# A change to a kernel

A Trainium2 kernel in raw Bass. Each change is traced through the code before it is run; then its result is given, and at the end why.

## The inputs

From the reference program:

~~~python
D_MODEL = 1024
BATCH = 1
SEQ = 256
DEPTH = 2
F32 = jnp.float32
RMS_EPS = 1e-6
NEG = -1e30
N_ATTN_HEADS = 8
ATTN_HEAD_DIM = 64
ATTN_WIDTH = N_ATTN_HEADS * ATTN_HEAD_DIM
REL_BUCKETS = 32
REL_MAX_DIST = 1024
SSD_HEADS = 24
SSD_HEAD_DIM = 64
SSD_INNER = SSD_HEADS * SSD_HEAD_DIM
SSD_GROUPS = 4
SSD_STATE = 128
SSD_CONV = 4
SSD_CHUNK = 128
SSD_XBC = SSD_INNER + 2 * SSD_GROUPS * SSD_STATE
SWA_KV_HEADS = 2
SWA_WINDOW = 128
SWA_BLOCK = 128
GDN_HEADS = 12
GDN_HEAD_DIM = 128
GDN_INNER = GDN_HEADS * GDN_HEAD_DIM
GDN_CONV = 4
GDN_CHUNK = 64
MOBA_BLOCK = 256
MOBA_TOPK = 3
MOBA_QBLOCK = 128
FFN_DIM = 2816
FFN_CONV = 3
MIX_WIDTH = SSD_INNER + ATTN_WIDTH
AB_SIZES = (SSD_INNER, SSD_XBC, SSD_HEADS, ATTN_WIDTH, SWA_KV_HEADS * ATTN_HEAD_DIM, SWA_KV_HEADS * ATTN_HEAD_DIM)
AB_COLS = sum(AB_SIZES)
AB_SPLITS = tuple(int(v) for v in np.cumsum(AB_SIZES)[:-1])
CD_COLS = sum(CD_SIZES)
CD_SPLITS = tuple(int(v) for v in np.cumsum(CD_SIZES)[:-1])
~~~

The reference program's inputs, by name, type and shape:

~~~text
x: float32 [1, 256, 1024]
c: float32 [1, 1024]
rel_bias: float32 [32, 8]
norm_w: float32 [2, 4, 1024]
ada_w: float32 [2, 1024, 6144]
ada_b: float32 [2, 6144]
ab_w_in: float32 [1, 1024, 4888]
ab_w_out: float32 [1, 2048, 1024]
ssd_conv_w: float32 [1, 4, 2560]
ssd_conv_b: float32 [1, 2560]
ssd_dt_bias: float32 [1, 24]
ssd_a_log: float32 [1, 24]
ssd_d: float32 [1, 24]
ssd_norm_w: float32 [1, 1536]
swa_sinks: float32 [1, 8]
cd_w_in: float32 [1, 1024, 7704]
cd_w_out: float32 [1, 2048, 1024]
gdn_conv_w: float32 [1, 4, 4608]
gdn_dt_bias: float32 [1, 12]
gdn_a_log: float32 [1, 12]
gdn_norm_w: float32 [1, 128]
ffn_w_up: float32 [2, 1024, 5632]
ffn_conv_w: float32 [2, 3, 5632]
ffn_conv_b: float32 [2, 5632]
ffn_w_down: float32 [2, 2816, 1024]
~~~

## The kernel

This version passes the check below. Parts that the changes do not touch are left out, as marked.

~~~python
from contextlib import ExitStack
import numpy as np
import concourse.bass as bass
from concourse import mybir
F32 = mybir.dt.float32
F32R = mybir.dt.float32r
ACT = mybir.ActivationFunctionType
ALU = mybir.AluOpType
AX = mybir.AxisListType
ds = bass.ds
P = 128
D_MODEL, SEQ = 1024, 256
DT = D_MODEL // P
NB = SEQ // P
# ... lines 15 to 17 left out
GH, GD, GC = 12, 128, 64
# ... lines 19 to 46 left out
LEVELS = 6
CST, CST_COLS = {}, 0
for _name, _n in (("ident", 128), ("ident_wrap", 64), ("ones", 128), ("triu", 128), ("triu_chunk", 128), ("same_chunk", 128),
                  ("reverse", 128), ("keep", 128), ("keep_chunk", 64), ("level", LEVELS * 64),
# ... lines 51 to 53 left out
def constants():
    c = np.zeros((P, CST_COLS), np.float32)
    p, f = np.arange(P)[:, None], np.arange(P)[None, :]
    put = lambda name, v: c.__setitem__((slice(None), slice(CST[name], CST[name] + v.shape[1])), v)
# ... lines 58 to 61 left out
    put("triu_chunk", (p <= f) & (p // GC == f // GC))
    put("same_chunk", p // GC == f // GC)
    put("reverse", p + f == P - 1)
    put("keep", np.where(f >= p, -NEG, NEG))
    s, t = p % GC, np.arange(GC)[None, :]
    put("keep_chunk", np.where(t >= s, -NEG, NEG))
    for lv in range(LEVELS):
        b = 1 << lv
        m = (s // (2 * b) == t // (2 * b)) & (s // b % 2 == 0) & (t // b % 2 == 1)
        c[:, CST["level"] + lv * GC:CST["level"] + (lv + 1) * GC] = m
# ... lines 72 to 86 left out
def build(nc, w_dram, ada_dram, x_dram, prm_dram, row_dram, cst_dram, bucket_dram, rel_dram, scratch, out_dram):
    with ExitStack() as ctx:
        sem = lambda name: ctx.enter_context(nc.semaphore(name))
# ... lines 90 to 101 left out
        KB = 1024
# ... lines 103 to 159 left out
        h_in = sb("h_in", [P, 1536], at=arena + 52 * KB)
        xd = sb("xd", [P, 1536], at=arena + 58 * KB)
        lmat = sb("lmat", [P, 2, 4, P], at=arena + 64 * KB)
        mmat = sb("mmat", [P, 2, 4, P], at=arena + 68 * KB)
        cexp = sb("cexp", [P, 2, 4, P], at=arena + 72 * KB)
        y_ssd = sb("y_ssd", [P, ZT, SEQ], at=at_lo)
        y_sq = sb("y_sq", [P, 4, 3, SEQ], at=arena + 64 * KB)
        group_rms = sb("group_rms", [P, 256], at=arena + 76 * KB)
        group_inv = sb("group_inv", [P, 256], at=arena + 77 * KB)
        y_mix = sb("y_mix", [P, ZT, SEQ], at=arena)
        NS = NB * GH
        v_tok = sb("v_tok", [P, NB, GH, GD], at=arena + 48 * KB)
        k_tok = sb("k_tok", [P, NB, GH, GD], at=arena + 36 * KB)
        attn_t = sb("attn_t", [P, NS, GC], at=arena + 60 * KB)
        state = sb("state", [P, GH, GD], at=arena + 72 * KB)
        dec = sb("dec", [P, NS, GC], at=at_lo + 12 * KB)
        sys_t = sb("sys_t", [P, NS, GC], at=arena + 72 * KB)
        inv = sb("inv", [P, NS, GC], at=at_hi + 12 * KB)
        step_y = sb("step_y", [P, NS, GC], at=at_hi)
        inv_t = sb("inv_t", [P, NS, GC], at=at_lo + 12 * KB)
        off = sb("off", [P, NS, GC], at=arena + 66 * KB)
        egc = sb("egc", [P, NS, P], at=extra)
        q_sq = sb("q_sq", [P, 3, 2, SEQ], at=at_hi + 8 * KB)
        k_junk = sb("k_junk", [P, 4, GD], at=at_hi)
        resid = sb("resid", [P, 2, 2, 4, GD], at=at_hi)
        v_new = sb("v_new", [P, 2, 3, 4, GD], at=at_lo)
        o_tok = sb("o_tok", [P, NB, GH, GD], at=extra)
        o_sq = sb("o_sq", [P, 3, 4, GD], at=at_hi + 8 * KB)
        o_t = sb("o_t", [P, 3, 4, P], at=arena)
        PB = [ctx.enter_context(nc.psum_tensor(f"proj{i}", [P, 512], F32)) for i in range(4)]
        AB = [ctx.enter_context(nc.psum_tensor(f"acc{i}", [P, 512], F32)) for i in range(4)]
        BANKS = PB + AB
        ada_ps = AB[3]
        def C(name, a=0, n=None, p0=0, p1=P):
            n = n or 128
            return cst[p0:p1, CST[name] + a:CST[name] + a + n]
        EPS = cst[:, CST["eps"]:CST["eps"] + 1]
        acc = lambda k: AB[k // 2][:, (k % 2) * SEQ:(k % 2 + 1) * SEQ]
        y_bank = lambda a, b: AB[2 * b + a]
        tile_at = lambda k: 18 + k if k < 4 else k - 4
        in_landed = [sem(f"in_landed{i}") for i in range(5)]
        bias_vec_stored, hankel_landed, out_stored = sem("bias_vec_stored"), sem("hankel_landed"), sem("out_stored")
        w_landed = [sem(f"w_landed{i}") for i in range(4)]
        ada_landed = [sem(f"ada_landed{i}") for i in range(8)]
        w_rounded, w_split, w_used = sem("w_rounded"), sem("w_split"), sem("w_used")
        ada_rows_mm, ada_copied = sem("ada_rows_mm"), sem("ada_copied")
        ada_terms, ada_added, mods_read = sem("ada_terms"), sem("ada_added"), sem("mods_read")
        act_step, dve_step = sem("act_step"), sem("dve_step")
        rel_ones, prm_turned, prm_ready, c_ready = (sem(n) for n in ("rel_ones", "prm_turned", "prm_ready", "c_ready"))
        vec_mm, vec_copied, hankel_mm, bias_ready = (sem(n) for n in ("vec_mm", "vec_copied", "hankel_mm", "bias_ready"))
        gain_made, g_spread, g_copied = (sem(n) for n in ("gain_made", "g_spread", "g_copied"))
        y_first, y_sqd, y_part, y_root, y_scaled, x_ready = (
            sem(n) for n in ("y_first", "y_sqd", "y_part", "y_root", "y_scaled", "x_ready"))
        x_sq, x_part, x_root, x_diag, x_turned, h_plain, h_scaled, h_rounded, h_ready = (
            sem(n) for n in ("x_sq", "x_part", "x_root", "x_diag", "x_turned", "h_plain", "h_scaled", "h_rounded", "h_ready"))
        z_silu = sem("z_silu")
        dt_read, conv_first, conv_taps, conv_done = (sem(n) for n in ("dt_read", "conv_first", "conv_taps", "conv_done"))
        copied = sem("copied")
        dt_copied, dt_turned, v0_copied, v0_turned = (sem(n) for n in ("dt_copied", "dt_turned", "v0_copied", "v0_turned"))
        up_first, up_taps, gelu_done, prod_done, g_rounded, g_ready = (
            sem(n) for n in ("up_first", "up_taps", "gelu_done", "prod_done", "g_rounded", "g_ready"))
        s_scored, s_biased, s_max, s_exp, s_norm = (sem(n) for n in ("s_scored", "s_biased", "s_max", "s_exp", "s_norm"))
        s_turned, s_copied, s_out, s_rounded, s_ready = (
            sem(n) for n in ("s_turned", "s_copied", "s_out", "s_rounded", "s_ready"))
        gate_abs, gate_exp, gate_ln, gate_ready = (sem(n) for n in ("gate_abs", "gate_exp", "gate_ln", "gate_ready"))
        d_item_mm, d_item, d_cum_mm, d_cum, d_tail, d_xd = (sem(n) for n in ("ssd_item_mm", "ssd_item", "ssd_cum_mm", "ssd_cum", "ssd_tail", "ssd_xd"))
        d_stepped = sem("ssd_stepped")
        d_decay_mm, d_diff, d_decay, d_mmat, d_y_mm, d_y = (
            sem(n) for n in ("ssd_decay_mm", "ssd_diff", "ssd_decay", "ssd_mmat", "ssd_y_mm", "ssd_y"))
        d_gated, d_sq, d_sum, d_root, d_inv, d_spread, d_mix, d_rounded, mix_ready = (
            sem(n) for n in ("ssd_gated", "ssd_sq", "ssd_sum", "ssd_root", "ssd_inv", "ssd_spread", "ssd_mix", "ssd_rounded", "mix_ready"))
        q_sqd, q_summed, q_read, k_sqd, k_root, k_scaled = (
            sem(n) for n in ("q_sqd", "q_summed", "q_read", "k_sqd", "k_root", "k_scaled"))
        v_turned, v_copied, k_turned, k_copied = (sem(n) for n in ("v_turned", "v_copied", "k_turned", "k_copied"))
        g_cum_mm, g_cum, g_tail, g_tot = (sem(n) for n in ("gdn_cum_mm", "gdn_cum", "gdn_tail", "gdn_total"))
        g_decay_mm, g_diff, g_decay, g_gram_mm, g_gram = (
            sem(n) for n in ("gdn_decay_mm", "gdn_diff", "gdn_decay", "gdn_gram_mm", "gdn_gram"))
        i_off, i_y_mm, i_y, i_z_mm, i_zt_mm, i_inv = (
            sem(n) for n in ("inv_off", "inv_y_mm", "inv_y", "inv_z_mm", "inv_zt_mm", "inv_done"))
        g_scaled = sem("gdn_scaled")
# ... lines 240 to 246 stand in the diff
        freed = {}
        totals = {}
        for name, (n0, cnt) in PARTS.items():
            key = {"dt": (dt_read, 1), "conv": (conv_taps, 3), "up": (up_taps, 2)}.get(name[:-1], (copied, 1))
            if name[:-1] in ("out", "down"):
                continue
            for n in range(n0, n0 + cnt):
                at = totals.get(name[:-1] if key[1] > 1 else str(key[0]), 0) + key[1]
                totals[name[:-1] if key[1] > 1 else str(key[0])] = at
                freed[n] = (key[0], at, key[1])
        def bank_id(n):
            name = next(q for q, (n0, cnt) in PARTS.items() if n0 <= n < n0 + cnt)
            if name == "z1":
                return 6 if n >= PARTS["z1"][0] + 4 else 1
            return n % 4 if name[:-1] in ("dt", "conv", "up") else n % 2
        banks = {n: BANKS[bank_id(n)] for n in freed}
        before = {n: max((m for m in freed if m < n and bank_id(m) == bank_id(n)), default=None) for n in freed}
        def units(e, name, step):
            cnt = PARTS[name][1]
            for k in range(min(4, cnt)):
                step(k, 0, k)
            span = 8 if name[:-1] == "down" else 4
            groups = 0 if name[:-1] == "out" else 1 if name[:-1] == "down" else max(cnt - 4, 0) // span
            if groups > 0:
                with e.Fori(0, groups) as g:
                    i = g * (span // 4)
                    for j in range(4, 4 + span):
                        step(4 * i + j, i, j)
            for k in range(min(4, cnt) + span * groups, cnt):
                step(k, 0, k)
        def w_half(n, a):
            s = (2 * n + a) % 4
            return w_hi[:, s], w_lo[:, s], raw[:, n % 4, 4 * a:4 * a + 4]
        def ada_slots(m, count=1):
            units_ = next(q for q in ADA_RINGS if m in q)
            size = ADA_RINGS[units_]
            ring = ada_long if size == 8 else ada_out1 if size == 6 else ada_ssd if units_[0] == 36 else ada_mid if m in ADA_MID else ada_first
            return ring[:, m % size:m % size + count], size
        quad_rows = lambda i: (PB[2 - i % 2] if i < 4 else PB[3] if i > 6 else PB[2] if i == 5 else AB[3])[:, P * (i % 2 + 1):P * (i % 2 + 2)]
        ada_buffer = lambda p: (ada_pairs if 72 <= ADA_GROUPS[p][0] < 92 else ada_sum)[:, p % 2]
        ada_group = lambda m: next(p for p, q in enumerate(ADA_GROUPS) if m in q)
        names = {}
        def S(name, a=0, n=48, p0=0, p1=P):
            names.setdefault(name, len(names))
            assert len(names) <= 34
            return small[p0:p1, names[name], a:a + n]
        NORM_AT = {"y_ms": 0, "y_part": 4, "y_rms": 6, "y_inv": 8, "x_ms": 10, "x_rms": 12, "x_inv": 14, "root_table": 16, "x_part": 17}
        M = lambda name, a, n: S("norm", NORM_AT[name] + a, n)
        def bc(ap, *shape):
            return ap.broadcast_to(list(shape))
        def one(ap):
            return ap.rearrange("p (a t) -> p a t", a=1)
        last_copy = {q: freed[PARTS[q][0] + PARTS[q][1] - 1][1] for q in ("k0", "v0", "z0", "k1", "v1", "z1")}
        O_BANK = (AB[3], PB[2])
        Y_BANK = (AB[2], AB[3], PB[2])
        POSTS = ("out0", "down0", "out1", "down1")
        G_BANKS = ((PB[0], PB[1]), (PB[1], PB[3]), (PB[0], PB[3]), (PB[1], PB[3]))
        G_ROWS = (g_low, g_low, g_high, g_low)
        ADA_BANK = {"down0": PB[0], "q1": PB[3], "k1": PB[3],
                    "v1": PB[3], "out1": PB[1], "down1": PB[2]}
        ADA_AFTER = {("down0", 20): 68, ("q1", 3): 72,
                     ("k1", 1): 74, ("k1", 3): 76, ("v1", 1): 78, ("down1", 3): 92, ("down1", 4): 94}
        for k in (5, 7, 9, 11, 13, 14):
            ADA_AFTER["out1", k] = 80 + k // 2 * 2 - 4
        ADA_AFTER["out1", 14] = 90
        for k in range(5, 20, 4):
            ADA_AFTER["down0", k] = 52 + k - 5
        def k_tail(name, k):
            if name == "out1":
                return not 2 <= k < 14
            count = {"down0": 20}.get(name, 4)
            return k >= count if isinstance(k, int) else count <= 4
        V_BANK = (PB[0], PB[1])
        OUT_STEPS = [(g, b) for g in range(GH // 4) for b in range(NB)]
        GRAM_BANK = (AB[0], AB[1], AB[3], PB[3], PB[0], PB[3])
        SCAN_O = (PB[1], AB[0], AB[1])
        row_half = lambda c: slice(c % 2 * GC, c % 2 * GC + GC)
        SCAN = [(c, g) for c in range(SEQ // GC) for g in range(GH // 4)]
        block = ctx.enter_context(nc.Block())
        @block.sync
        def _(sp):
# ... lines 328 to 429 left out
            for q, (b, c) in enumerate(((0, slice(0, D_MODEL)), (1, slice(0, 512)), (1, slice(512, D_MODEL)))):
# ... lines 431 to 434 left out
        def _(pe):
            def mm(out, a, b, start=True, stop=True):
                return pe.matmul(out, a, b, start=start, stop=stop, skip_group_check=True)
# ... lines 438 to 526 left out
            def accumulate(post, some):
                name = POSTS[post]
                n0, cnt = PARTS[name]
                for k in some:
# ... lines 531 to 535 left out
                    for a in range(2):
                        pe.wait_ge(w_split, 2 * n + a + 1)
                        hi, lo = (w.rearrange("p a b -> p (a b)") for w in w_half(n, a)[:2])
                        for b in range(NB):
                            t = slice(b * P, b * P + P)
# ... lines 541 to 651 left out
            def ssd_outputs(n):
# ... lines 653 to 656 left out
                for q in range(4):
                    h = h0 + q
                    p0 = SSD_P * (h % 2)
                    o, f = Y_BANK[n % 3][p0:p0 + SSD_P, (q // 2) * P:(q // 2 + 1) * P], slice(SSD_P * h, SSD_P * h + SSD_P)
# ... lines 661 to 664 left out
            def ssd():
# ... lines 666 to 678 left out
                for b in range(NB):
                    bank = item(7 + b)
                    for g in range(SSD_G):
                        t = slice(b * P, b * P + P)
# ... lines 683 to 737 left out
            def stacks(out, a, b, m):
                for q in range(8):
                    for j in range(2):
                        r = row_half(j)
                        last = mm(out[r, q * GC:q * GC + GC], a[r, 8 * m + q], b[r, 8 * m + q] if b is not None else C("ident_chunk", 0, GC, r.start, r.stop))
                return last
            def query_lengths(n):
                pe.wait_ge(q_sqd, n + 1)
                for e in range(2):
                    for b in range(NB):
                        col = 96 + b * GH + 2 * n + e
                        for j in range(2):
                            t = slice(b * P + (1 - j) * GC, b * P + (2 - j) * GC)
                            last = mm(PB[3][row_half(j), col:col + 1], q_sq[:, n % 3, e, t], C("ones", 0, 1))
                last.then_inc(q_summed, 1)
            def turn_keys(n):
# ... lines 754 to 756 left out
                    pe.wait_ge(k_copied, n - 3)
                    pe.wait_ge(k_sqd, 4 * n - 12)
                for q in range(4):
                    b, h = (4 * n + q) // GH, (4 * n + q) % GH
                    last = pe.transpose(AB[n % 4][:, q * P:q * P + P], conv1[:, 12 + h, b * P:b * P + P], C("ident"))
                last.then_inc(k_turned, 1)
            def turn_values(n):
                if n < 4:
                    pe.wait_ge(k_copied, n + 3)
                    pe.wait_ge(k_sqd, 4 * n + 12)
                else:
                    pe.wait_ge(v_copied, n - 3)
                for q in range(4):
                    b, h = (4 * n + q) // GH, (4 * n + q) % GH
                    last = pe.transpose(AB[(n + 2) % 4][:, q * P:q * P + P], conv1[:, 24 + h, b * P:b * P + P], C("ident"))
                last.then_inc(v_turned, 1)
            def decay_sums():
                pe.wait_ge(gate_ready, 2)
                either = [bc(C("same_chunk", j * GC, 1), P, P) for j in range(2)]
                for q, summed in enumerate([C("triu_chunk"), C("same_chunk")] + either):
                    last = mm(PB[2][:, 24 * q:24 * q + 24], summed, S("da", 0, 24))
                last.then_inc(g_cum_mm, 1)
            def decays(n):
                if n < 4:
                    pe.wait_ge(v_copied, n + 3)
                else:
                    pe.wait_ge(g_decay, n - 3)
                for q in range(4):
                    last = mm(AB[n % 4][:, q * P:q * P + P], bc(S("da", 4 * n + q, 1), P, P), C("triu_chunk"))
                last.then_inc(g_decay_mm, 1)
            def gram(m):
                for w, rhs in ((0, 12), (1, 0)):
                    for q in range(8):
                        b, h = (8 * m + q) // GH, (8 * m + q) % GH
                        for j in range(2):
                            t = slice(b * P + j * GC, b * P + j * GC + GC)
                            last = mm(GRAM_BANK[2 * m + w][j * GC:j * GC + GC, q * GC:q * GC + GC], conv1[:, 12 + h, t],
                                      conv1[:, rhs + h, t])
                    last.then_inc(g_gram_mm, 1)
            def gdn():
                pe.wait_ge(g_gram, 6)
                for lv in range(LEVELS):
                    for m in range(3):
                        if lv:
                            pe.wait_ge(i_off, 3 * lv + m + 1)
                            pe.wait_ge(i_inv, 3 * (lv - 1) + m + 1)
                        else:
                            pe.wait_ge(i_off, m + 1)
                        stacks(BANKS[m], off, inv if lv else None, m).then_inc(i_y_mm, 1)
                    if not lv:
                        continue
                    for m in range(3):
                        at = 3 * (lv - 1) + m + 1
                        if at + 4 <= ZT:
                            project("z1", some=(at + 3,))
                        pe.wait_ge(i_y, at)
                        if lv < LEVELS - 1:
                            stacks(BANKS[3 + m], inv_t, step_y, m).then_inc(i_z_mm, 1)
                        stacks(BANKS[m], step_y, inv_t, m).then_inc(i_zt_mm, 1)
                pe.wait_ge(i_inv, 3 * LEVELS)
                pe.wait_ge(g_scaled, 4)
                def states(n):
                    c, g = SCAN[n]
                    if not c:
                        return
                    pe.wait_ge(c_state, 3 * (c - 1) + g + 1)
                    if n >= 4:
                        pe.wait_ge(c_resid, n)
                    if n >= 6:
                        pe.wait_ge(c_o, n - 5)
                    for q in range(4):
                        h = 4 * g + q
                        last = mm(BANKS[0][row_half(c), q * GD:q * GD + GD], conv1[:, 12 + h, c * GC:c * GC + GC], state[:, h])
                        mm(SCAN_O[n % 3][row_half(c + 1), q * GD:q * GD + GD], conv1[:, h, c * GC:c * GC + GC], state[:, h], q == 0, False)
                    last.then_inc(c_ks_mm, 1)
                def update(n):
                    c, g = SCAN[n]
                    pe.wait_ge(c_vnew, n + 1)
                    if c == 3:
                        return
# ... lines 837 to 854 stand in the diff
                            c_, g_ = SCAN[m]
                            h = 4 * g_ + q
                            last = mm(SCAN_O[m % 3][row_half(c_ + 1), q * GD:q * GD + GD], attn_t[:, c_ // 2 * GH + h],
                                      v_new[:, c_ % 2, g_, q], not c_, True)
                            if q == 3:
                                last.then_inc(c_o_mm, 1)
                pe.wait_ge(copied, last_copy["z1"])
                for n in range(len(SCAN) + 2):
                    if n < len(SCAN):
                        states(n)
                    if n >= 2:
                        update(n - 2)
                    if n >= 1:
                        solve_and_read(n - 1, n - 2)
                pe.wait_ge(c_o, 12)
                for n, (g, b) in enumerate(OUT_STEPS):
                    if n % 2 == 0:
                        accumulate(2, (n // 2,))
                    pe.wait_ge(o_scaled, n + 1)
                    if n >= 3:
                        pe.wait_ge(o_mixed, n - 2)
                    for q in range(4):
                        last = mm(PB[1 + n % 3][:, q * P:q * P + P], o_tok[:, b, 4 * g + q], C("ident", GC, P))
                    last.then_inc(o_turned, 1)
                accumulate(2, (3,))
            pe.wait_ge(in_landed[0], 16)
            pe.wait_ge(in_landed[1], 16)
            for g in range(PRM_G):
                last = pe.transpose(PB[g // 4][:, (g % 4) * P:(g % 4 + 1) * P], prm_rows[:, g, :], C("ident"))
            last.then_inc(prm_turned, 1)
            pe.wait_ge(c_ready, 1)
            for i in range(4):
                ada_quad(i)
                if i:
                    ada_turn(i - 1)
                if i == 1:
                    turn_x(0, 0, range(4))
                    turn_x(0, 1, range(4))
            pe.wait_ge(in_landed[4], 32)
            pe.wait_ge(rel_ones, 1)
            for v in range(2):
                last = mm(PB[2 * v][0:AH, 0:384], rel[0:33, :], bucket[0:33, v, :])
            last.then_inc(vec_mm, 1)
            ada_turn(3)
            pe.wait_ge(vec_copied, 1)
            project_first(PARTS["dt0"][0], 0)
            project("conv0")
            bias_tiles(0)
            pe.wait_ge(conv_taps, 3 * XBC_T)
            project("q0")
            project("k0")
            project("v0")
            attention(0)
            ssd()
            accumulate(0, range(4, MIX_T))
            keep_busy(0, "up0", 5)
            turn_x(1, 0, range(4))
            turn_x(1, 1, (0, 1))
            project_first(PARTS["up0"][0], 1)
            project("up0", done=1)
            accumulate(1, range(FT))
            keep_busy(1, "dt1", 5)
            turn_x(2, 0, range(4))
            turn_x(2, 1, (0, 1))
            project_first(PARTS["dt1"][0], 2)
            project("conv1")
            bias_tiles(1)
            pe.wait_ge(conv_taps, 3 * (XBC_T + GQ_T))
            for k in range(4):
                project("q1", some=(k,))
                if k < 2:
                    turn_keys(2 * k)
                    turn_keys(2 * k + 1)
                elif k == 2:
                    decay_sums()
                else:
                    turn_keys(4)
                    turn_keys(5)
            for k in range(4):
                project("k1", some=(k,))
# ... lines 935 to 957 left out
        def _(act):
# ... lines 959 to 1139 left out
            def gates(layer):
                n = 48 if layer == 0 else 24
                heads = (SSD_H, GH)[layer]
# ... lines 1143 to 1221 left out
            def gdn():
                flat = lambda ap: ap.rearrange("p a b -> p (a b)")
                for lv in range(1, LEVELS):
                    for m in range(3):
                        s8 = slice(8 * m, 8 * m + 8)
                        act.wait_ge(i_y_mm, 3 * lv + m + 1)
                        act.activation(flat(step_y[:, s8]), BANKS[m][:, :], ACT.Copy).then_inc(i_y, 1)
                        if 3 * (lv - 1) + m + 4 < ZT:
                            stream("z1", z_to_silu, some=(3 * (lv - 1) + m + 4,))
                for n, (c, g) in enumerate(SCAN):
                    b, r, bank = c // 2, row_half(c + 1), SCAN_O[n % 3]
# ... lines 1233 to 1235 left out
                    for q in range(4):
                        act.activation(o_sq[r, g, q], bank[r, q * GD:q * GD + GD], ACT.Square,
                                       accum_out=S("o_rms", b * GH + 4 * g + q, 1, r.start, r.stop)).then_inc(o_sqd, 1)
# ... lines 1239 to 1330 left out
        def _(dve):
# ... lines 1332 to 1396 left out
            def taps(dst, w, ps, width, done, base, between):
                for s in range(1, width):
# ... lines 1399 to 1402 left out
                    dve.scalar_tensor_tensor(dst(slice(s, SEQ)), ps(slice(0, SEQ - s)), w(width - 1 - s), dst(slice(s, SEQ)),
                                             ALU.mult, ALU.add).then_inc(done, 1)
            def read_dt(layer):
                heads = (SSD_H, GH)[layer]
# ... lines 1407 to 1468 left out
            def post_norm(post):
# ... lines 1470 to 1472 left out
                def add(b):
# ... lines 1474 to 1476 left out
                    for c in (slice(0, D_MODEL),) if b == 0 else (slice(0, 512), slice(512, D_MODEL)):
# ... lines 1478 to 1572 left out
            def gates(layer):
                n, heads = (48, SSD_H) if layer == 0 else (24, GH)
# ... lines 1575 to 1593 left out
            def ssd():
                gates(0)
                dve.wait_ge(in_landed[3], 16)
                for half in range(2):
                    r = slice(half * 64, half * 64 + 64)
# ... lines 1599 to 1622 left out
                def weights(n):
# ... lines 1624 to 1627 left out
                    for g in range(h0 // HPG, (h0 + 3) // HPG + 1):
                        q = slice(max(HPG * g - h0, 0), min(HPG * g + HPG - h0, 4))
# ... lines 1630 to 1634 left out
                def outputs(n):
                    b, t0 = n // 6, 2 * (n % 6)
                    dve.wait_ge(d_y_mm, n + 1)
                    for q in range(2):
                        c = slice(b * P, b * P + P)
# ... lines 1640 to 1642 left out
                def gate(g):
                    t = slice(3 * g, 3 * g + 3)
# ... lines 1645 to 1685 left out
            def keys(n):
                dve.wait_ge(g_tail, 1)
                dve.wait_ge(k_sqd, 4 * n + 4)
                b, h = 4 * n // GH, 4 * n % GH
                dve.tensor_tensor(k_tok[:, b, h:h + 4], AB[n % 4][:, :].rearrange("p (a d) -> p a d", a=4),
                                  stack(S("tail", 4 * n, 4), GD), ALU.mult).then_inc(k_copied, 1)
# ... lines 1692 to 1696 left out
            def value_tiles(n):
                dve.wait_ge(k_root, 1)
                dve.wait_ge(v_turned, n + 1)
                b, h = 4 * n // GH, 4 * n % GH
                dve.tensor_tensor(v_tok[:, b, h:h + 4], AB[(n + 2) % 4][:, :].rearrange("p (a d) -> p a d", a=4),
                                  stack(S("k_len", 4 * n, 4), GD), ALU.mult).then_inc(v_copied, 1)
            def decays(n):
                keep = bc(C("keep_chunk", 0, GC).rearrange("p (a d) -> p a d", a=1), P, 4, GC)
                dve.wait_ge(g_decay_mm, n + 1)
                ps = AB[n % 4][:, :].rearrange("p (a d) -> p a d", a=4)
                for j in range(2):
                    r = slice(j * GC, j * GC + GC)
                    last = dve.tensor_tensor(dec[r, 4 * n:4 * n + 4], ps[r, :, r], stack(S("cum", 4 * n, 4, r.start, r.stop), GC), ALU.subtract)
                link(last)
                dve.tensor_tensor(dec[:, 4 * n:4 * n + 4], dec[:, 4 * n:4 * n + 4], keep, ALU.min).then_inc(g_diff, 1)
            def query_lengths():
                dve.wait_ge(q_summed, 6)
                dve.tensor_scalar(S("o_eps", 0, 24), PB[3][:, 96:120], EPS_COL, EPS_COL * GD, ALU.add, ALU.mult).then_inc(q_read, 1)
            def off_blocks(lv, m):
                s8 = slice(8 * m, 8 * m + 8)
                mask = bc(C("level", lv * GC, GC).rearrange("p (a d) -> p a d", a=1), P, 8, GC)
                dve.tensor_tensor(off[:, s8], sys_t[:, s8], mask, ALU.mult).then_inc(i_off, 1)
            def systems(m):
                ident = bc(C("ident_chunk", 0, GC).rearrange("p (a d) -> p a d", a=1), P, 8, GC)
                s8 = slice(8 * m, 8 * m + 8)
# ... lines 1722 to 1724 left out
                link(dve.tensor_tensor(sys_t[:, s8], sys_t[:, s8], stack(S("beta", 8 * m, 8), GC), ALU.mult))
# ... lines 1726 to 1730 left out
                dve.tensor_tensor(inv_t[:, s8], ident, off[:, s8], ALU.subtract)
            def gdn():
                ident = bc(C("ident_chunk", 0, GC).rearrange("p (a d) -> p a d", a=1), P, 8, GC)
                def scale_chunks(first, b):
                    t = conv1[:, first:first + GH, b * P:b * P + P]
                    dve.tensor_tensor(t, t, egc[:, b * GH:b * GH + GH], ALU.mult).then_inc(g_scaled, 1)
                for lv in range(LEVELS):
                    if lv == 0:
                        for m in range(3):
                            s8 = slice(8 * m, 8 * m + 8)
                            dve.wait_ge(i_y_mm, m + 1)
                            dve.tensor_tensor(inv[:, s8], ident, three(BANKS[m]), ALU.subtract).then_inc(i_inv, 1)
                    if lv < LEVELS - 1:
# ... lines 1744 to 1746 left out
                    if lv:
                        for m in range(3):
                            s8 = slice(8 * m, 8 * m + 8)
                            dve.wait_ge(i_inv, 3 * (lv - 1) + m + 1)
                            if lv < LEVELS - 1:
                                dve.wait_ge(i_z_mm, 3 * (lv - 1) + m + 1)
                                dve.tensor_tensor(inv[:, s8], inv[:, s8], three(BANKS[3 + m]), ALU.subtract)
                            dve.wait_ge(i_zt_mm, 3 * (lv - 1) + m + 1)
                            dve.tensor_tensor(inv_t[:, s8], inv_t[:, s8], three(BANKS[m]), ALU.subtract).then_inc(i_inv, 1)
                            if 3 * (lv - 1) + m + 4 < ZT:
                                stream("z1", some=(3 * (lv - 1) + m + 4,))
                        if lv < LEVELS - 1:
                            scale_chunks(12 * (lv % 2), (lv - 1) // 2)
                def residual(n):
                    c, g = SCAN[n]
                    b, r = c // 2, slice((c % 2) * GC, (c % 2) * GC + GC)
                    if c == 0:
                        if n >= 2:
                            dve.wait_ge(c_tr_mm, n - 1)
                        dve.tensor_copy(resid[r, 0, n % 2], v_tok[r, b, 4 * g:4 * g + 4]).then_inc(c_resid, 1)
                    else:
                        dve.wait_ge(c_ks_mm, n - 2)
                        dve.tensor_tensor(resid[r, c % 2, n % 2], v_tok[r, b, 4 * g:4 * g + 4],
                                          BANKS[0][r, :].rearrange("p (a d) -> p a d", a=4), ALU.subtract).then_inc(c_resid, 1)
                def values(n):
                    c, g = SCAN[n]
                    b, r = c // 2, slice((c % 2) * GC, (c % 2) * GC + GC)
                    dve.wait_ge(c_tr_mm, n + 1)
                    dve.tensor_tensor(v_new[r, c % 2, g], BANKS[2 + n % 2][r, :].rearrange("p (a d) -> p a d", a=4),
                                      stack(S("beta", b * GH + 4 * g, 4, r.start, r.stop), GD), ALU.mult).then_inc(c_vnew, 1)
                def states(n):
# ... lines 1778 to 1782 left out
                    if c == 0:
                        dve.tensor_copy(state[:, 4 * g:4 * g + 4], BANKS[6 + n % 2][:, :].rearrange("p (a d) -> p a d", a=4)).then_inc(c_state, 1)
                        return
                    for q in range(4):
                        h = 4 * g + q
                        last = dve.scalar_tensor_tensor(state[:, h], state[:, h], S(f"tot{j}", b * GH + h, 1),
                                                        BANKS[6 + n % 2][:, q * GD:q * GD + GD], ALU.mult, ALU.add)
                    last.then_inc(c_state, 1)
                dve.wait_ge(g_tot, 2)
                dve.wait_ge(zeroed, 1)
# ... lines 1793 to 1799 left out
                def o_rest(n):
                    g, b = OUT_STEPS[n]
                    dve.wait_ge(o_rounded, n + 1)
                    t = slice(b * P, b * P + P)
# ... lines 1804 to 1808 left out
                def scale(n):
                    g, b = OUT_STEPS[n]
                    o = o_tok[:, b, 4 * g:4 * g + 4]
                    dve.tensor_tensor(o, o, stack(S("o_inv", b * GH + 4 * g, 4), GD), ALU.mult).then_inc(o_scaled, 1)
                dve.wait_ge(o_sqd, 48)
                dve.scalar_tensor_tensor(S("o_rms", 0, 24), S("o_rms", 0, 24), 1.0 / GD, S("o_eps", 0, 24), ALU.mult, ALU.add).then_inc(o_ms, 1)
# ... lines 1815 to 1830 left out
                                             prm[:, PRM["gdn_norm"]:PRM["gdn_norm"] + 1],
                                             zs1[:, 4 * g:4 * g + 4, b * P:b * P + P], ALU.mult, ALU.mult).then_inc(o_mixed, 1)
                    if n:
                        o_rest(n - 1)
                o_rest(5)
            def mixer(layer):
                stream(f"dt{layer}")
                conv(layer)
                dve.wait_ge(dt_read, layer + 1)
                if layer == 0:
                    stream("q0")
                if layer:
                    for k in range(4):
                        stream("q1", some=(k,))
                        if k == 0:
                            gates(1)
                        elif k == 2:
                            decay_sums()
                            for n in range(4):
                                keys(n)
                    for k in range(4):
                        stream("k1", some=(k,))
                        if k == 0:
                            keys(4)
                            keys(5)
                            scaled_beta()
                        else:
                            value_tiles(2 * k - 2)
                            value_tiles(2 * k - 1)
                    for k in range(3):
                        decays(2 * k)
                        decays(2 * k + 1)
                        stream("v1", some=(k,))
                    read_mods(72, 80, PB[3])
                    query_lengths()
                else:
                    stream("k0")
                if layer == 0:
                    stream("v0")
                    attention(0)
                    ssd()
                    read_mods(16, 52, PB[3])
                    for which_ in range(1, 4):
                        make_gain(0, which_, 2)
                else:
                    attention(1)
                    gdn()
                stream(f"out{layer}", some=range(2 if layer else 6, MIX_T))
            dve.memset(rel[32:33, :], 1.0).then_inc(rel_ones, 1)
            dve.wait_ge(prm_turned, 1)
            dve.tensor_copy(prm[:, 0:512], PB[0][:, :])
            dve.tensor_copy(prm[:, 512:PRM_G * P], PB[1][:, 0:PRM_G * P - 512]).then_inc(prm_ready, 1)
            dve.wait_ge(c_ready, 1)
            unit_x(0, 0)
            unit_x(0, 1)
            dve.wait_ge(vec_mm, 1)
            for v in range(2):
                last = dve.tensor_copy(bias_vec[0:AH, v], PB[2 * v][0:AH, 0:384])
            last.then_inc(vec_copied, 1)
            read_mods(0, 16, PB[3])
            make_gain(0, 0, 1)
            split_half(0, 0)
            split_half(0, 1)
            pre_norm(0, PARTS["dt0"][0])
            split_half(1, 0)
            split_half(1, 1)
            mixer(0)
            post_norm(0)
            pre_norm(1, PARTS["up0"][0])
            up(0)
            stream("down0")
            post_norm(1)
            pre_norm(2, PARTS["dt1"][0])
            mixer(1)
            post_norm(2)
            pre_norm(3, PARTS["up1"][0])
            up(1)
            stream("down1")
            post_norm(3)
        @block.gpsimd
# ... lines 1911 to 1916 stand in the diff
def unit_rows(w):
    return w.reshape(-1, P, D_MODEL).transpose(1, 0, 2)
def unit_wide(w, first):
    return w[:, first:first + 512].reshape(4, 2, P, 512).transpose(2, 0, 1, 3).reshape(P, 4, 8 * P)
def kernel(**inputs):
    import concourse.bacc as bacc
    from concourse.bass_utils import run_bass_kernel_spmd
    v = {k: np.asarray(a) for k, a in inputs.items()}
    zeros = np.zeros((D_MODEL, P - 24), np.float32)
    def out_units(w):
        return unit_rows(np.concatenate([w[12 * P:], w[:12 * P]]))
    def mixer_units(w, n_z, n_conv, n_att, gates_at, z_at, conv_at, att_at, wide):
        gates = np.concatenate([w[:, gates_at:gates_at + 24], zeros], axis=1)
        return ([unit_columns(gates, 0, 1), unit_columns(w, conv_at, n_conv), unit_columns(w, att_at, n_att)]
                + ([unit_wide(w, wide)] if wide else []) + [unit_columns(w, z_at, n_z)])
    def ffn_units(layer):
        w = v["ffn_w_up"][layer]
        both = np.stack([unit_columns(w, 0, FT), unit_columns(w, FT * P, FT)], axis=2)
        return [both.reshape(P, 2 * FT, 8 * P), unit_rows(v["ffn_w_down"][layer])]
    ab, cd = v["ab_w_in"][0], v["cd_w_in"][0]
    w_stream = np.ascontiguousarray(np.concatenate(
        mixer_units(ab, ZT, XBC_T, 6, 4096, 0, 1536, 4120, None) + [out_units(v["ab_w_out"][0])] + ffn_units(0)
        + mixer_units(cd, ZT, GQ_T, 8, 6144, 4608, 0, 6168, 7192) + [out_units(v["cd_w_out"][0])] + ffn_units(1), axis=1))
    ada_stream = np.ascontiguousarray(np.concatenate([unit_columns(v["ada_w"][layer], 0, 48) for layer in range(2)], axis=1))
    prm = np.concatenate([v[k].reshape(-1, P) for k in ("c", "ada_b", "norm_w", "ssd_conv_w", "ssd_conv_b", "ssd_norm_w",
                                                        "gdn_conv_w", "gdn_norm_w", "ffn_conv_w", "ffn_conv_b")])
    prm = np.concatenate([prm, np.zeros((PRM_G * P - PRM_COLS, P), np.float32)]).reshape(PRM_G, P, P).transpose(1, 0, 2)
    rows = np.concatenate([v[k].reshape(1, -1) for k in ("ssd_dt_bias", "ssd_a_log", "ssd_d", "swa_sinks", "gdn_dt_bias",
                                                         "gdn_a_log")], axis=1)
    arrays = {
        "w_stream": w_stream, "ada_stream": ada_stream,
        "x_tiles": np.ascontiguousarray(v["x"][0].reshape(NB, P, D_MODEL).transpose(1, 0, 2)),
        "prm": np.ascontiguousarray(prm), "rows": np.ascontiguousarray(rows),
        "constants": constants(), "buckets": bucket_rows(), "rel_bias": np.ascontiguousarray(v["rel_bias"]),
    }
    nc = bacc.Bacc("TRN2", target_bir_lowering=False, num_devices=1)
    aps = [nc.dram_tensor(f"in_{k}", a.shape, mybir.dt.from_np(a.dtype), kind="ExternalInput").ap() for k, a in arrays.items()]
    scratch = nc.dram_tensor("bias_scratch", (AH, 2, 384), F32).ap()
    out = nc.dram_tensor("out_tiles", (P, NB, D_MODEL), F32, kind="ExternalOutput").ap()
    build(nc, *aps, scratch, out)
    r = run_bass_kernel_spmd(nc, [{f"in_{k}": a for k, a in arrays.items()}], core_ids=[0])
    got = r.results[0]["out_tiles"]
    return np.ascontiguousarray(got.transpose(1, 0, 2)).reshape(1, SEQ, D_MODEL)
~~~

## The check

Each version is built for the chip and then run in the instruction-level simulator with its race detector on. The run must end, and the outputs must be finite and agree with the reference within bounds. A version can fail by a data race, a semaphore race, a deadlock, NaN or inf, wrong values, a read of memory that it has not written, or a refusal by the build. The simulator fills memory that was never written with NaN and refuses most reads of bytes that still belong to an earlier tile.

## Change 1, to the kernel above

~~~diff
--- before.py
+++ after.py
@@ -240,7 +240,7 @@
         c_ks_mm, c_resid, c_tr_mm, c_vnew, c_o_mm, c_o, c_u_mm, c_state = (
             sem(n) for n in ("scan_ks_mm", "scan_resid", "scan_tr_mm", "scan_vnew", "scan_o_mm", "scan_o", "scan_u_mm", "scan_state"))
         o_ms = sem("o_ms")
-        zeroed = sem("zeroed")
+        zeroed, resid_zeroed = sem("zeroed"), sem("resid_zeroed")
         o_sqd, o_root, o_scaled, o_turned, o_mixed, o_rounded = (
             sem(n) for n in ("o_sqd", "o_root", "o_scaled", "o_turned", "o_mixed", "o_rounded"))
         o_split = sem("o_split")
@@ -837,18 +837,22 @@
                     if n >= 2:
                         pe.wait_ge(c_state, n - 1)
                     for q in range(4):
-                        last = mm(BANKS[6 + n % 2][:, q * GD:q * GD + GD], k_tok[:, c // 2, 4 * g + q], v_new[:, c % 2, g, q])
+                        for e in range(2):
+                            last = mm(BANKS[6 + n % 2][row_half(e), q * GD:q * GD + GD], k_tok[:, c // 2, 4 * g + q, e * GC:e * GC + GC], v_new[:, c % 2, g, q])
                     last.then_inc(c_u_mm, 1)
                 def solve_and_read(n, m):
                     if n < len(SCAN):
                         c, g = SCAN[n]
                         pe.wait_ge(c_resid, n + 1)
+                        if n == 1:
+                            pe.wait_ge(resid_zeroed, 2)
                         if n >= 2:
                             pe.wait_ge(c_vnew, n - 1)
                     for q in range(4):
                         if n < len(SCAN):
                             h = 4 * g + q
-                            last = mm(BANKS[2 + n % 2][row_half(c), q * GD:q * GD + GD], inv_t[row_half(c), c // 2 * GH + h], resid[row_half(c), c % 2, n % 2, q])
+                            rows_ = slice(0, P) if n else row_half(c)
+                            last = mm(BANKS[2 + n % 2][row_half(c), q * GD:q * GD + GD], inv_t[rows_, c // 2 * GH + h], resid[rows_, c % 2, n % 2, q])
                             if q == 3:
                                 last.then_inc(c_tr_mm, 1)
                         if m >= 0:
@@ -1911,6 +1915,12 @@
         def _(pool):
             pool.wait_ge(s_ready, 8)
             pool.memset(v_new[:, :, :, :, :], 0.0).then_inc(zeroed, 1)
+            pool.wait_ge(i_zt_mm, 3 * (LEVELS - 1))
+            pool.wait_ge(zeroed, 1)
+            for j in range(2):
+                if j:
+                    pool.wait_ge(resid_zeroed, 1)
+                pool.memset(resid[row_half(1 - j), j], 0.0).then_inc(resid_zeroed, 1)
 def unit_columns(w, first, count, width=P):
     v = w[:, first:first + count * width].reshape(8, P, count, width)
     return v.transpose(1, 2, 0, 3).reshape(P, count, 8 * P)
~~~

### Trace

1. The hunks in order.
 - Names: adds semaphore `resid_zeroed`.
 - `update`: each `k_tok` by `v_new` matmul becomes two, with 64 stationary columns each, into `row_half(e)` of `BANKS[6 + n % 2]`.
 - `solve_and_read`: a wait for `resid_zeroed` 2 at n == 1. The operands `inv_t` and `resid` take 128 partitions for n ≥ 1 and rows 0..63 for n = 0. The output stays `row_half(c)` of `BANKS[2 + n % 2]`.
 - gpsimd: waits `i_zt_mm` 15 and `zeroed` 1, then two memsets over halves of `resid`.

2. Semaphore. It is created by `sem("resid_zeroed")`. The printed names come to roughly 150, against the 256 on the core, of which some are reserved. Only gpsimd increments it, once per memset, to 1 and 2. Between them gpsimd waits for 1, and that value can only come from the first memset. The PE waits for 2, which needs both. No foreign increment can meet either wait.

3. `update` numerically. For n = 0, q = 0 the old form wrote 128 partitions from `k_tok[:, 0, 0]`, with 128 columns. Now e = 0 takes columns 0..63 to partitions 0..63, and e = 1 takes columns 64..127 to partitions 64..127. An output partition is a stationary column, so the halves land where the full product put them. For n = 8 (c = 2, g = 2), `k_tok[:, 1, 8 + q, ...]` and `v_new[:, 0, 2, q]` follow the same pattern. c = 3 returns early, as before.

4. Does the repeated start flag damage the bank? Each matmul has `start=True`. The Trainium skill's PSUM page says `first_mm` clears bits, not data, over the bank and the written quadrants. At q = 1 the bits of q = 0 clear while its data stays, and nothing accumulates onto it later. Both halves use all 128 contraction rows, so no two row tiles meet in the bank. The increment is on e = 1, q = 3. The TensorE page states that MATMULs start and complete in program order, so `c_u_mm` covers all eight. The `c_state` wait stands before the loop and covers both halves.

5. Which bytes do the memsets cover? `resid` is [128, 2, 2, 4, 128] fp32: 8 KiB at `at_hi`, 4 KiB per first index. j = 0 clears rows 64..127 of index 0; j = 1 clears rows 0..63 of index 1. `residual` writes `resid[r, c % 2, n % 2]` with r = rows 0..63 for even c and rows 64..127 for odd c. The memsets are exactly the complement, both n % 2 slots included. DVE and gpsimd therefore share no byte and need no order between them. A gpsimd memset of fp32 in SBUF on 64 partitions starting at 0 or 64 is legal.

6. Could a memset overwrite live data? `step_y`, 24 * 64 * 4 = 6 KiB, sits at `at_hi` and is read by `stacks(BANKS[3 + m], inv_t, step_y, m)` and `stacks(BANKS[m], step_y, inv_t, m)`. `i_zt_mm` rises three times at each of lv = 1..5, so it ends at 15 = 3 * (LEVELS - 1), the awaited value. At the last level no z product is issued, and earlier ones precede in PE order. Hence 15 means every `step_y` read is done. The ACT writes precede those reads through `i_y`. `k_junk` (2 KiB) belongs to the key lengths, whose `k_sqd` the PE awaited up to 24 in `turn_values`. `q_sq` and `o_sq` start at 8 KiB and `inv` at 12 KiB, beyond `resid`. Tiles in the omitted lines 103 to 159 are not visible; nothing printed points to another occupant.

7. First trips of the solve.
 - n = 0: `rows_` is `row_half(0)`, the old operands, so no zeros are needed.
 - n = 1 (c = 0, slot 1): reads index 0, all rows. Rows 0..63 come from `residual(1)`, guarded by `c_resid` 2; rows 64..127 are zero, guarded by `resid_zeroed` 2.
 - n = 2: the n == 1 wait has already passed on this queue and holds for it.
 - n = 3 (c = 1, slot 1): index 1, rows 64..127 are the residual, rows 0..63 are zero from j = 1.

8. Middle and last trips. n = 6 (c = 2, slot 0) reads index 0, where DVE has rewritten rows 0..63 only; rows 64..127 still hold zero. n = 11 (c = 3, slot 1) reads index 1, with DVE data in the upper rows and zeros in the lower. No printed writer touches the zero halves during the scan, so one clearing lasts.

9. Is the wider product the same number? `inv_t[:, c // 2 * GH + h]` holds the even chunk's inverse in rows 0..63 and the odd chunk's in rows 64..127. For c = 0 the sum is the right 64-row product plus the odd inverse times zero. That could be NaN only if the extra rows were unwritten or infinite. DVE writes `inv_t` on all rows in `systems` and updates all rows from `BANKS[m]`, both halves of which `stacks` fills. The PE waits for `i_inv` 18 before the scan. The extra rows are thus landed inverse entries, and they contribute zero.

10. Shapes: lhsT [128, 64], rhs [128, 128], output 64 partitions at 0 or 64, one 512-byte column run. `states` already uses this geometry with `conv1` and `state`. A wider row span conflicts with no open group: the interleaved `SCAN_O` groups live in PB[1], AB[0], AB[1], while these outputs are in PB[2], PB[3].

11. Can the new waits close a cycle? gpsimd needs `i_zt_mm` 15, produced before the PE enters its scan, and `zeroed`, its own earlier memset. The PE waits at n = 1 only after both are reachable. `s_ready` 8 was already a prerequisite, since DVE waits for `zeroed`. Neither memset depends on the scan, so no cycle forms.

12. Weighing. The riskiest new access is the full-height read of `resid` at n = 1, closed by `pe.wait_ge(resid_zeroed, 2)`. The other is the memset over old `step_y` bytes, closed by `pool.wait_ge(i_zt_mm, 3 * (LEVELS - 1))`. The residual doubt is an unprinted tile at `at_hi`. The forecast is a pass.

Verdict before the run: it passes the check (chance of passing: 90 in 100).

### Result

The version passed the check. It also gave the right result on a Trainium2 chip.

## Why change 1 passed

A near version failed with a data race:

~~~text
RaceCondition: Serialization hazard (Pool instruction with Q7 core 4 writing SBUF partitions 64-79 then Pool instruction with Q7 core 0 writing SBUF partitions 64-79): the earlier instruction is Pool instruction #5 and engine Pool is only synchronized with Pool instructions through #4 when the current instruction issues; two Q7 cores both reading, or both writing, the same 16 SBUF partitions at the same time can corrupt data and hang the Pool engine (seen on trn2 hardware). Make the Pool engine wait for the earlier instruction's completion before it issues the current one.
Earlier instruction:
[cut]
~~~

From that version to this one:

~~~diff
--- before.py
+++ after.py
@@ -1917,5 +1917,8 @@
             pool.memset(v_new[:, :, :, :, :], 0.0).then_inc(zeroed, 1)
             pool.wait_ge(i_zt_mm, 3 * (LEVELS - 1))
+            pool.wait_ge(zeroed, 1)
             for j in range(2):
+                if j:
+                    pool.wait_ge(resid_zeroed, 1)
                 pool.memset(resid[row_half(1 - j), j], 0.0).then_inc(resid_zeroed, 1)
 def unit_columns(w, first, count, width=P):
~~~

The easiest place to break is the Pool queue. `pool.memset(v_new[:, :, :, :, :], 0.0)` starts at partition 0. The first new memset, j = 0, covers `row_half(1)` and starts at partition 64. Cores are counted from the start partition, so core 4 writes partitions 64 to 79 in the first instruction and core 0 writes them in the second. The buffers differ, but the partitions are shared.

The Trainium skill's GPSIMD page says consecutive Pool instructions are no barrier between the cores. The message extends this to two writes of the same 16 partitions and says it was seen on trn2 hardware. It names exactly this core pair, with the earlier instruction #5 and Pool synchronized only through #4; #5 is likely the `v_new` memset.

`pool.wait_ge(zeroed, 1)` closes it, since `zeroed` is that memset's completion. The wait on `i_zt_mm` comes from the PE and does not cover it.

The j = 1 memset starts at 0, so cores 0 to 3 serve partitions 0 to 63, the same cores as in the `v_new` memset, while j = 0 used 64 to 127. That pair shares no partitions, so by this rule `pool.wait_ge(resid_zeroed, 1)` is not what cures the message; either line alone is not run.

The data side also holds: `pe.wait_ge(resid_zeroed, 2)` precedes the first full-height read of `resid`.

The trace in hindsight. The trace reached the pass without its main reason. Step 5 calls the memset legal at start 0 or 64 and checks it only against DVE. Step 11 treats `zeroed` only as a possible deadlock, and step 12 ranks the full-height read of `resid` and the overwrite of `step_y` as riskiest. No step asks why Pool waits on its own memset. Steps 3, 5, 7, 8 and 9 correctly establish the halves, the zeros and the product, and step 6 places the clearing after `step_y`. Step 6 left open tiles in the omitted lines; the pass shows no such clash in the simulator, and the chip result was right.

To carry over. When a change adds Pool instructions whose start partition differs from a neighbour's, map the cores from each start partition and check that a wait on the earlier instruction's completion stands wherever different cores meet the same 16 partitions, even in different buffers.
